# Forming the weight-quarter sums inside the feed-forward phase instead of beside the mixers

A Trainium2 kernel in Tile, reviewed for correctness before it was run.

## The reference

~~~python
import jax
import jax.numpy as jnp
from jax import lax
import numpy as np
D_MODEL = 1024
BATCH = 1
SEQ = 2048
DEPTH = 1
N_META = 16
D_MIX = D_MODEL
CONV_WIDTH = D_MIX // 4
HG_WIDTH = D_MIX // 2
HG_HEAD_DIM = 128
HG_HEADS = HG_WIDTH // HG_HEAD_DIM
POOL_WIDTH = D_MIX - CONV_WIDTH - HG_WIDTH
POOL_WINDOWS = (2, 4, 8, 16)
POOL_GROUPS = len(POOL_WINDOWS)
POOL_GROUP_DIM = POOL_WIDTH // POOL_GROUPS
SHORT_CONV_K = 3
FFN_CONV_K = 3
D_FF = 2816
CHUNK = 64
D_IN = 3 * CONV_WIDTH + 4 * HG_WIDTH + POOL_WIDTH
ALPHA = (2 * DEPTH) ** 0.25
BETA = (8 * DEPTH) ** -0.25
LN_EPS = 1e-5
RMS_EPS = 1e-6
F_FLOOR = 1e-30
SPLIT_SIZES = (CONV_WIDTH,) * 3 + (HG_WIDTH,) * 4 + (POOL_WIDTH,)
SPLIT_IDX = tuple(int(s) for s in np.cumsum(SPLIT_SIZES)[:-1])
kernel_name = "hymba_conv_hgrn2_pool_deepnorm"
def causal_dwconv(x, w, b=None):
    K = w.shape[-1]
    L = x.shape[1]
    xp = jnp.pad(x, ((0, 0), (K - 1, 0), (0, 0)))
    y = xp[:, 0:L, :] * w[:, 0]
    for k in range(1, K):
        y = y + xp[:, k:k + L, :] * w[:, k]
    if b is not None:
        y = y + b
    return y
def layer_norm(x, g, b):
    xf = x.astype(jnp.float32)
    mu = jnp.mean(xf, axis=-1, keepdims=True)
    var = jnp.mean(jnp.square(xf - mu), axis=-1, keepdims=True)
    return ((xf - mu) * lax.rsqrt(var + LN_EPS) * g + b).astype(x.dtype)
def short_conv_mixer(bg, cg, v, w_conv):
    return bg * causal_dwconv(cg * v, w_conv)
def multiscale_pool_mixer(v, w_pool, pool_scale):
    B, L, _ = v.shape
    vf = v.astype(jnp.float32)
    c = jnp.pad(jnp.cumsum(vf, axis=1), ((0, 0), (1, 0), (0, 0)))
    t = jnp.arange(L)
    outs = []
    for gi, win in enumerate(POOL_WINDOWS):
        lo, hi = gi * POOL_GROUP_DIM, (gi + 1) * POOL_GROUP_DIM
        cg = c[..., lo:hi]
        prev = jnp.pad(cg, ((0, 0), (win, 0), (0, 0)))[:, 1:L + 1]
        count = jnp.minimum(t + 1, win).astype(jnp.float32)[:, None]
        outs.append((cg[:, 1:] - prev) / count - vf[..., lo:hi])
    d = jnp.stack(outs, axis=2)
    y = jnp.einsum('blgc,gcd->blgd', d, w_pool).reshape(B, L, POOL_WIDTH)
    return (y * pool_scale).astype(v.dtype)
def hgrn2_mixer(q, fz, i, gz, lb, g_norm):
    B, L, _ = q.shape
    f32 = jnp.float32
    fz = fz.astype(f32)
    lb = lb.astype(f32)
    sig = jax.nn.sigmoid(fz)
    f = lb + (1.0 - lb) * sig
    log_f = jnp.log(jnp.maximum(f, F_FLOOR))
    k = (1.0 - lb) * (1.0 - sig)
    pad = CHUNK - N_META
    def to_chunks(a):
        a = jnp.pad(a.astype(f32), ((0, 0), (pad, 0), (0, 0)))
        n = a.shape[1] // CHUNK
        return a.reshape(B, n, CHUNK, HG_HEADS, HG_HEAD_DIM).transpose(1, 0, 3, 2, 4)
    qc = to_chunks(q.astype(f32) * (HG_HEAD_DIM ** -0.5))
    kc, ic, gc = to_chunks(k), to_chunks(i), to_chunks(log_f)
    mask = jnp.tril(jnp.ones((CHUNK, CHUNK), dtype=bool))[:, :, None]
    def step(S, xs):
        qb, kb, ib, gb = xs
        G = jnp.cumsum(gb, axis=2)
        o_inter = jnp.einsum('bhtd,bhde->bhte', qb * jnp.exp(G), S)
        diff = G[:, :, :, None, :] - G[:, :, None, :, :]
        decay = jnp.where(mask, jnp.exp(jnp.where(mask, diff, 0.0)), 0.0)
        A = jnp.einsum('bhtd,bhsd,bhtsd->bhts', qb, kb, decay)
        o_intra = jnp.einsum('bhts,bhse->bhte', A, ib)
        G_last = G[:, :, -1:, :]
        S_new = jnp.exp(G_last[:, :, 0, :, None]) * S + jnp.einsum(
            'bhsd,bhse->bhde', kb * jnp.exp(G_last - G), ib)
        return S_new, o_inter + o_intra
    S0 = jnp.zeros((B, HG_HEADS, HG_HEAD_DIM, HG_HEAD_DIM), f32)
    _, o = lax.scan(step, S0, (qc, kc, ic, gc))
    o = o.transpose(1, 0, 3, 2, 4).reshape(B, -1, HG_HEADS, HG_HEAD_DIM)[:, pad:]
    o = o * lax.rsqrt(jnp.mean(jnp.square(o), axis=-1, keepdims=True) + RMS_EPS) * g_norm
    o = o * jax.nn.silu(gz.astype(f32).reshape(B, L, HG_HEADS, HG_HEAD_DIM))
    return o.reshape(B, L, HG_WIDTH).astype(q.dtype)
def hybrid_layer(x, lb, w_in, w_conv, w_pool, pool_scale, hg_norm_g, w_o, ln1_g, ln1_b,
                 w_up, w_ffn_conv, b_ffn_conv, w_down, ln2_g, ln2_b):
    h = x @ w_in
    cb, cc, cv, hq, hf, hi, hgate, pv = jnp.split(h, SPLIT_IDX, axis=-1)
    y_conv = short_conv_mixer(cb, cc, cv, w_conv)
    y_hg = hgrn2_mixer(hq, hf, hi, hgate, lb, hg_norm_g)
    y_pool = multiscale_pool_mixer(pv, w_pool, pool_scale)
    mix = jnp.concatenate([y_conv, y_hg, y_pool], axis=-1) @ w_o
    x = layer_norm(ALPHA * x + mix, ln1_g, ln1_b)
    u = causal_dwconv(x @ w_up, w_ffn_conv, b_ffn_conv)
    gate, val = jnp.split(u, 2, axis=-1)
    ffn = (jax.nn.silu(gate) * val) @ w_down
    return layer_norm(ALPHA * x + ffn, ln2_g, ln2_b)
def setup_inputs(seed: int = 0) -> dict:
    key = jax.random.key(seed)
    ks = jax.random.split(key, 17)
    f32 = jnp.float32
    def nrm(k, shape):
        return jax.random.normal(k, shape, f32)
    col_scale = jnp.concatenate([
        jnp.ones((2 * CONV_WIDTH,), f32), jnp.full((CONV_WIDTH,), BETA, f32),
        jnp.ones((2 * HG_WIDTH,), f32), jnp.full((HG_WIDTH,), BETA, f32),
        jnp.ones((HG_WIDTH,), f32), jnp.full((POOL_WIDTH,), BETA, f32)])
    return {
        'x': nrm(ks[0], (BATCH, SEQ, D_MODEL)),
        'meta_tokens': nrm(ks[1], (N_META, D_MODEL)),
        'hg_lower_bounds': 0.1 * nrm(ks[2], (DEPTH, HG_WIDTH)),
        'w_in': nrm(ks[3], (DEPTH, D_MODEL, D_IN)) * (D_MODEL ** -0.5) * col_scale,
        'w_conv': nrm(ks[4], (DEPTH, CONV_WIDTH, SHORT_CONV_K)) * (SHORT_CONV_K ** -0.5),
        'w_pool': nrm(ks[5], (DEPTH, POOL_GROUPS, POOL_GROUP_DIM, POOL_GROUP_DIM)) * (POOL_GROUP_DIM ** -0.5),
        'pool_scale': 1.0 + 0.02 * nrm(ks[6], (DEPTH, POOL_WIDTH)),
        'hg_norm_g': 1.0 + 0.02 * nrm(ks[7], (DEPTH, HG_HEAD_DIM)),
        'w_o': nrm(ks[8], (DEPTH, D_MIX, D_MODEL)) * (D_MIX ** -0.5) * BETA,
        'ln1_g': 1.0 + 0.02 * nrm(ks[9], (DEPTH, D_MODEL)),
        'ln1_b': 0.02 * nrm(ks[10], (DEPTH, D_MODEL)),
        'w_up': nrm(ks[11], (DEPTH, D_MODEL, 2 * D_FF)) * (D_MODEL ** -0.5),
        'w_ffn_conv': nrm(ks[12], (DEPTH, 2 * D_FF, FFN_CONV_K)) * (FFN_CONV_K ** -0.5),
        'b_ffn_conv': 0.02 * nrm(ks[13], (DEPTH, 2 * D_FF)),
        'w_down': nrm(ks[14], (DEPTH, D_FF, D_MODEL)) * (D_FF ** -0.5) * BETA,
        'ln2_g': 1.0 + 0.02 * nrm(ks[15], (DEPTH, D_MODEL)),
        'ln2_b': 0.02 * nrm(ks[16], (DEPTH, D_MODEL)),
    }
def reference(x, meta_tokens, hg_lower_bounds, w_in, w_conv, w_pool, pool_scale, hg_norm_g,
              w_o, ln1_g, ln1_b, w_up, w_ffn_conv, b_ffn_conv, w_down, ln2_g, ln2_b):
    B = x.shape[0]
    meta = jnp.broadcast_to(meta_tokens[None].astype(x.dtype), (B, N_META, D_MODEL))
    h = jnp.concatenate([meta, x], axis=1)
    p = jax.nn.softmax(hg_lower_bounds.astype(jnp.float32), axis=0)
    lbs = jnp.cumsum(p, axis=0) - p[0]
    for l in range(DEPTH):
        h = hybrid_layer(h, lbs[l], w_in[l], w_conv[l], w_pool[l], pool_scale[l], hg_norm_g[l],
                         w_o[l], ln1_g[l], ln1_b[l], w_up[l], w_ffn_conv[l], b_ffn_conv[l],
                         w_down[l], ln2_g[l], ln2_b[l])
    return h[:, N_META:]
_first_inputs = setup_inputs
def setup_inputs(seed=0):
    import zlib
    import numpy as np
    out = dict(_first_inputs(seed))
    spreads = {}
    factors = {'meta_tokens': 6.655,
     'pool_scale': 8.0,
     'hg_norm_g': 8.0,
     'ln1_g': 2.728,
     'ln1_b': 2.792,
     'b_ffn_conv': 6.836,
     'ln2_g': 2.862,
     'ln2_b': 2.858}
    for name, (base, spread) in spreads.items():
        noise = np.random.default_rng([zlib.crc32(name.encode()), seed]).standard_normal(out[name].shape)
        drawn = base * np.exp(spread * noise) if base else spread * noise
        out[name] = jnp.asarray(drawn.astype(out[name].dtype))
    for name, factor in factors.items():
        out[name] = (out[name] * factor).astype(out[name].dtype)
    return out
_narrow_inputs = setup_inputs
def setup_inputs(seed=0):
    out = dict(_narrow_inputs(seed))
    wider = {'pool_scale': 5.3, 'hg_norm_g': 3.29, 'ln2_g': 3.22, 'ln2_b': 3.22}
    for name, times in wider.items():
        mean = out[name].mean()
        out[name] = (mean + times * (out[name] - mean)).astype(out[name].dtype)
    return out
_drawn_inputs = setup_inputs
def setup_inputs(seed=0):
    import zlib
    import numpy as np
    out = dict(_drawn_inputs(seed))
    spreads = {}
    factors = {}
    for name, (base, spread) in spreads.items():
        noise = np.random.default_rng([zlib.crc32(name.encode()), seed]).standard_normal(out[name].shape)
        drawn = base * np.exp(spread * noise) if base else spread * noise
        out[name] = jnp.asarray(drawn.astype(out[name].dtype))
    for name, factor in factors.items():
        out[name] = (out[name] * factor).astype(out[name].dtype)
    return out
~~~

## The kernel before

This version passed the check below.

Parts that the change does not touch are left out, as marked.

~~~python
import math
from collections import deque
from contextlib import ExitStack
from itertools import chain
import concourse.bass as bass
import concourse.tile as tile
from concourse import mybir
from concourse.masks import make_identity
F32 = mybir.dt.float32
F32R = mybir.dt.float32r
U32 = mybir.dt.uint32
AF = mybir.ActivationFunctionType
ALU = mybir.AluOpType
PSUM = bass.MemoryType.PSUM
DRAM = bass.MemoryType.DRAM
P = 128
D = 1024
KT = D // P
SEQ = 2048
NM = 16
TOT = SEQ + NM
NB = 4
TB = SEQ // NB
TT = TB // P
WC = NM + TB
FF = 2816
FT = FF // P
NH = 4
HG = NH * P
T_CB, T_CC, T_CV, T_Q, T_F, T_PV = 0, 2, 4, 6, 10, 14
POOL_WINDOWS = (2, 4, 8, 16)
LEVELS = (2, 4, 8, 16, 32, 64)
ALPHA = 2.0 ** 0.25
LN_EPS = 1e-5
RMS_EPS = 1e-6
F_FLOOR = 1e-30
WORK = 9
AHEAD = 1000
BEHIND = 300
PACE = 1.0
UB = 2
UT = SEQ // UB
HK = FT // 2
XW = 514
W_OPS = ("a11", "s2", "a12", "s1", "s3", "s4", "a22")
X_OPS = ("b11", "t2", "b21", "t1", "t3", "b22", "t4")
def bcast_rows(row, n):
    return bass.AP(row.tensor, row.offset, [[0, n], row.ap[-1]])
class Common:
    def __init__(self, ctx, tc):
        self.tc, self.nc = tc, tc.nc
        nc = self.nc
        self.const = ctx.enter_context(tc.tile_pool(name="const", bufs=1))
        self.small = ctx.enter_context(tc.tile_pool(name="small", bufs=2))
        self.ps = ctx.enter_context(tc.tile_pool(name="ps", bufs=8, space=PSUM))
        self.raws = ctx.enter_context(tc.tile_pool(name="raw", bufs=4, side="right"))
        self.ident = self.const.tile([P, P], F32, name="ident")
        make_identity(nc, self.ident)
        one = self.const.tile([P, 1], F32, name="one")
        nc.vector.memset(one, 1.0)
        self.eps = self.const.tile([P, 2], F32, name="eps")
        nc.scalar.mul(self.eps[:, 0:1], one, LN_EPS)
        nc.scalar.mul(self.eps[:, 1:2], one, RMS_EPS)
    def open_out(self, ctx):
        act = ctx.enter_context(self.tc.tile_pool(name="cat", bufs=1, side="right"))
        self.wpool = ctx.enter_context(self.tc.tile_pool(name="w", bufs=3, side="right"))
        self.rows = ctx.enter_context(self.tc.tile_pool(name="rows", bufs=6, side="right"))
        self.out_const = act
        self.cat_hi = [act.tile([P, WC], F32R, name=f"chi{k}") for k in range(KT)]
        self.cat_lo = [act.tile([P, WC], F32R, name=f"clo{k}") for k in range(KT)]
    def open_in(self, ctx):
        act = ctx.enter_context(self.tc.tile_pool(name="act", bufs=1))
        self.xT_hi = [act.tile([P, WC], F32R, name=f"xhi{k}") for k in range(KT)]
        self.xT_lo = [act.tile([P, WC], F32R, name=f"xlo{k}") for k in range(KT)]
    def bank(self):
        return self.ps.tile([P, 512], F32, tag="bank", name="bank")
    def wide_row(self):
        return self.rows.tile([P, 4 * (UT // 4 + 2)], F32, tag="row", name="row")
    def row_tile(self):
        return self.wide_row()[:, 0:D]
    def raw_tile(self):
        return self.raws.tile([P, 1024], F32, tag="raw", name="raw")
# ... lines 83 to 90 left out
    def load_unit(self, src):
# ... lines 92 to 94 left out
        for g in range(2):
            with self.tc.high_priority(offset=AHEAD):
                hi = self.wpool.tile([P, 512], F32R, tag="w_hi", name="w_hi")
                lo = self.wpool.tile([P, 512], F32R, tag="w_lo", name="w_lo")
                self.split(hi, lo, raw[:, g * 512:(g + 1) * 512])
            yield g, hi, lo
    def cols_proj(self, unit, pieces):
# ... lines 102 to 109 left out
        return [(u, c, n) for (c, n), u in zip(pieces, banks)]
    def rows_proj(self, a_hi, a_lo, units, tiles, fill=None):
        banks = [self.bank() for _ in tiles]
        kt = len(a_hi)
# ... lines 114 to 124 left out
    def take_columns(self, src, first):
        for k in range(KT):
# ... lines 127 to 129 left out
            if k == 0 and first is not None:
                early = self.small.tile([P, KT * NM], F32, tag="early", name="early", bufs=1)
# ... lines 132 to 136 left out
    def load_norm(self, pool, g, b):
        self.g_sb = pool.tile([P, D], F32, tag="ln_g", name="ln_g")
        self.nc.gpsimd.dma_start(self.g_sb, bcast_rows(g, P))
        self.b_sb = pool.tile([P, D], F32, tag="ln_b", name="ln_b")
# ... lines 141 to 144 left out
    def norm_rows(self, tiles, n):
        nc = self.nc
        mv = self.small.tile([P, TT, 2], F32, tag="ln_mv", name="ln_mv")
        for t, r in enumerate(tiles):
            st = self.small.tile([P, 2, 6], F32, tag="ln_st", name="ln_st")
# ... lines 150 to 152 left out
        rs = self.small.tile([P, TT], F32, tag="ln_rs", name="ln_rs")
# ... lines 154 to 160 left out
class Mixers:
    def __init__(self, ctx, cm, lower, w_feat, w_rows, w_conv, w_pool, pool_scale, norm_g, w_o, x, xT, meta,
# ... lines 163 to 169 left out
        cpool = ctx.enter_context(tc.tile_pool(name="m_const", bufs=1))
        self.ipool = ctx.enter_context(tc.tile_pool(name="m_i", bufs=5))
        self.hpool = ctx.enter_context(tc.tile_pool(name="m_h", bufs=1))
        self.ng = cpool.tile([P, P], F32, name="ng")
        nc.gpsimd.dma_start(self.ng, bcast_rows(norm_g, P))
        self.ctaps = cpool.tile([P, 2, 3], F32, name="ctaps")
        nc.gpsimd.dma_start(self.ctaps, w_conv)
        self.pscale = cpool.tile([P, 2], F32, name="pscale")
        nc.gpsimd.dma_start(self.pscale, pool_scale)
        self.wp = cpool.tile([P, 2, P], F32, name="wp")
# ... lines 180 to 185 left out
        self.cnt = cpool.tile([P, 2, NM], F32, name="cnt")
# ... lines 187 to 194 left out
        self.a_buf = [cpool.tile([P, TT, P], F32, name=f"a{i}") for i in range(2)]
        self.a_meta = cpool.tile([NM, NM], F32, name="a_meta")
        for t in self.a_buf + [self.a_meta]:
            nc.vector.memset(t, 0.0)
        self.inv = cpool.tile([P, WC], F32, name="inv")
        nc.vector.memset(self.inv, 1.0)
        self.state = [cpool.tile([P, P], F32, name=f"state{h}") for h in range(NH)]
        self.chalo = [cpool.tile([P, 2], F32, name=f"chalo{m}") for m in range(2)]
        self.phalo = [cpool.tile([P, NM], F32, name=f"phalo{m}") for m in range(2)]
    def lower_bounds(self, pool, lower):
        nc = self.nc
        depth = lower.shape[2]
        z = pool.tile([P, NH, depth], F32, name="lb_z")
        nc.gpsimd.dma_start(z, lower)
        m = pool.tile([P, NH], F32, name="lb_m")
# ... lines 210 to 215 left out
        p0 = pool.tile([P, NH], F32, name="lb_p0")
        nc.vector.tensor_mul(p0, z[:, :, 0], m)
        self.lb = pool.tile([P, NH], F32, name="lb")
        nc.vector.tensor_sub(self.lb, p0, p0)
        self.oml = pool.tile([P, NH], F32, name="oml")
        nc.vector.tensor_scalar(self.oml, self.lb, -1.0, 1.0, op0=ALU.mult, op1=ALU.add)
        self.noml = pool.tile([P, NH], F32, name="noml")
        nc.vector.tensor_scalar(self.noml, self.oml, -1.0, None, op0=ALU.mult)
    def level_masks(self, pool):
        nc = self.nc
        self.masks = {}
        for h in (1, 2, 4, 8, 16):
            mk = pool.tile([P, P], F32, name=f"mask{h}")
# ... lines 229 to 253 left out
    def values(self, b, fill):
        vals = []
        for u, c, n in (yield from self.cm.rows_proj(self.cm.xT_hi, self.cm.xT_lo, self.w_rows[0],
                                                     self.row_tiles(b), fill)):
            t = self.ipool.tile([P, HG], F32, tag="val", name="val")
# ... lines 259 to 261 left out
    def gates(self, b, gates):
        for u, c, n in (yield from self.cm.rows_proj(self.cm.xT_hi, self.cm.xT_lo, self.w_rows[1],
                                                     self.row_tiles(b))):
            t = self.ipool.tile([P, HG], F32, tag="gate", name="gate")
# ... lines 266 to 270 left out
    def wide(self, tag, bufs):
        return self.hpool.tile([P, WC], F32, tag=tag, name=tag, bufs=bufs)
# ... lines 273 to 287 left out
    def head(self, b, h, q, k, pre, vals, gates, sums, outs):
# ... lines 289 to 325 left out
        for w in LEVELS:
            sl = slice(0 if b == 0 and w < NM else NM, WC)
            M = self.wide("work", WORK)
# ... lines 329 to 345 left out
        state = self.state[h]
        ogm = None
        if b == 0:
            pm = bank()
            nc.tensor.transpose(pm[0:NM, 0:P], kG[:, 0:NM], cm.ident)
            km = self.hpool.tile([P, P], F32, tag="km", name="km")
            nc.scalar.copy(km[0:NM], pm[0:NM, 0:P])
        pt = bank()
        for t, c in enumerate(main):
            nc.tensor.transpose(pt[:, t * P:(t + 1) * P], kG[:, c:c + P], cm.ident)
        kT = self.hpool.tile([P, TT * P], F32, tag="kT", name="kT")
# ... lines 357 to 366 left out
        st = self.hpool.tile([P, TT, P], F32, tag="st", name="st")
        nc.scalar.copy(st[:, 0, :], state)
        for t in range(TT):
            nc.vector.scalar_tensor_tensor(
                st[:, t + 1, :] if t + 1 < TT else state, in0=st[:, t, :],
                scalar=pre[:, main[t] + P - 1:main[t] + P], in1=pk[:, t * P:(t + 1) * P],
                op0=ALU.mult, op1=ALU.add)
        yield 1
        gt = [g[:, hc] for g in gates[:TT]]
        assert len(gt) == TT
        if b == 0:
            pm = bank()
            mm(pm[0:NM, 0:P], lhsT=Am, rhs=vals[TT][0:NM, hc], start=True, stop=True)
            ogm = self.hpool.tile([P, P], F32, tag="ogm", name="ogm", bufs=NH)
            sq = self.hpool.tile([P, P], F32, tag="sq", name="sq")
            nc.scalar.activation(sq[0:NM], pm[0:NM, 0:P], AF.Square, accum_out=sums[0:NM, h, TT:TT + 1])
            nc.vector.tensor_mul(ogm[0:NM], pm[0:NM, 0:P], gates[TT][0:NM, hc])
        po = bank()
        for t, c in enumerate(main):
            ot = po[:, t * P:(t + 1) * P]
            mm(ot, lhsT=qG[:, c:c + P], rhs=st[:, t, :], start=True, stop=False)
            mm(ot, lhsT=A[:, t, :], rhs=vt[t], start=False, stop=True)
        og = self.hpool.tile([P, TT, P], F32, tag="og", name="og", bufs=NH)
        for t in range(TT):
            sq = self.hpool.tile([P, P], F32, tag="sq", name="sq")
            nc.scalar.activation(sq, po[:, t * P:(t + 1) * P], AF.Square, accum_out=sums[:, h, t:t + 1])
            nc.vector.tensor_mul(og[:, t, :], po[:, t * P:(t + 1) * P], gt[t])
        outs.append((og, ogm))
    def finish(self, b, outs, sums):
        nc, cm = self.nc, self.cm
        rs = self.hpool.tile([P, NH, TT + 1], F32, tag="rs", name="rs", bufs=2)
        nc.scalar.activation(rs, sums, AF.Sqrt, scale=1.0 / P, bias=cm.eps[:, 1:2])
        nc.vector.reciprocal(rs, rs)
        yield 4
        for h, (og, ogm) in enumerate(outs):
            hi, lo = cm.cat_hi[2 + h], cm.cat_lo[2 + h]
            nc.vector.tensor_mul(og, og, rs[:, h, 0:TT].unsqueeze(2).to_broadcast([P, TT, P]))
# ... lines 404 to 407 left out
            if b == 0:
                nc.vector.tensor_scalar(ogm[0:NM], ogm[0:NM], rs[0:NM, h, TT:TT + 1], None, op0=ALU.mult)
                pm = cm.bank()
                nc.tensor.transpose(pm[:, 0:NM], ogm[0:NM], cm.ident[0:NM, 0:NM])
# ... lines 412 to 436 left out
    def pool_tile(self, b, m):
        nc, cm, s = self.nc, self.cm, self.span(b)
        H, W = NM, NM + WC
        def buf(name):
            return self.hpool.tile([P, W], F32, tag="cp", name=name, bufs=4)
        v = buf("pv")
        if b == 0:
            nc.gpsimd.memset(v[:, 0:H], 0.0)
            start = 0
        else:
            nc.gpsimd.tensor_copy(v[:, H:2 * H], self.phalo[m])
            start = H
# ... lines 449 to 452 left out
        prev, width = v, 1
        for gi, win in enumerate(POOL_WINDOWS[:2 * m + 2]):
            start += width
            hs = slice(0 if gi <= 2 * m else 64, P)
            cur = buf("pw")
            nc.gpsimd.tensor_add(cur[hs, start:W], prev[hs, start:W], prev[hs, start - width:W - width])
            if gi >= 2 * m:
                r = slice((gi - 2 * m) * 64, (gi - 2 * m + 1) * 64)
                nc.vector.scalar_tensor_tensor(
                    d[r, s], in0=cur[r, H + s.start:W], scalar=1.0 / win, in1=v[r, H + s.start:W],
# ... lines 463 to 466 left out
            prev, width = cur, win
        self.pooled.append((b, m, d))
    def pool_maps(self):
        nc, cm = self.nc, self.cm
# ... lines 471 to 480 left out
    def out_proj(self, b, half, res):
        nc, cm = self.nc, self.cm
        tiles = self.row_tiles(b)
        if half == 0:
            for c, n in tiles:
                r = cm.row_tile()
                t0 = b * TB + c - NM
                nc.scalar.dma_start(r[0:n], self.meta if n == NM else self.x[t0:t0 + n, :])
                res.append(r)
        nn = slice(half * 512, (half + 1) * 512)
        prod = yield from cm.rows_proj(cm.cat_hi, cm.cat_lo, self.w_o[half], tiles)
        for (u, c, n), r in zip(prod, res):
            nc.vector.scalar_tensor_tensor(r[0:n, nn], in0=r[0:n, nn], scalar=ALPHA, in1=u[0:n],
                                           op0=ALU.mult, op1=ALU.add)
        if half == 1:
# ... lines 496 to 498 left out
            for (c, n), r in zip(tiles, res):
                (nc.scalar if b + 1 < NB else nc.sync).dma_start(self.x1[b * TB + c:b * TB + c + n, :], r[0:n])
    def run(self, pending):
        cm = self.cm
        for b in range(NB):
            fill = cm.take_columns(self.xT[b], self.metaT if b == 0 else None)
            sums = self.hpool.tile([P, NH, TT + 1], F32, tag="sums", name="sums", bufs=2)
            self.nc.gpsimd.memset(sums, 1.0)
            outs, gates, res = [], [], []
            vals = yield from self.values(b, fill)
            for h in range(NH):
                q, k, pre = yield from self.head_inputs(b, h)
                pending.append(self.head(b, h, q, k, pre, vals, gates, sums, outs))
                if h == 0:
                    if b == 0:
# ... lines 514 to 517 left out
                if h == 2 and b > 0:
                    yield from self.out_proj(b - 1, 1, res)
            pending.append(self.finish(b, outs, sums))
            side = self.columns(b - 2) if b >= 2 else iter(())
            for _ in self.pool_and_conv(b):
                yield
                next(side, None)
            yield from side
    def pool_and_conv(self, b):
        for m in range(2):
# ... lines 528 to 534 left out
    def columns(self, b, tile=None):
        nc, cm = self.nc, self.cm
        tile = tile or (lambda: cm.row_tile()[:, 0:TB])
        r0 = NM + b * TB
        def load(k):
            xs = tile().rearrange("p (t c) -> p t c", t=TT)
            nc.sync.dma_start(xs, self.x1[r0:r0 + TB, k * P:(k + 1) * P].rearrange("(t p) c -> p t c", p=P))
            return xs
        if b == 0:
            xe = cm.row_tile()
            nc.sync.dma_start(xe[0:2], self.x1[r0 - 2:r0, :])
        ahead = load(0)
        yield
        for k in range(KT):
            xs = ahead
            if k + 1 < KT:
                ahead = load(k + 1)
            out = tile()
            pt = cm.bank()
# ... lines 554 to 557 left out
            if b == 0 and k == 0:
                ye = cm.small.tile([P, KT, 2], F32, tag="y_early", name="y_early", bufs=1)
                pe = cm.bank()
                for i in range(KT):
                    nc.tensor.transpose(pe[:, 2 * i:2 * i + 2], xe[0:2, i * P:(i + 1) * P], cm.ident[0:2, 0:2])
                nc.scalar.copy(ye, pe[:, 0:2 * KT].rearrange("p (k c) -> p k c", c=2))
                nc.scalar.dma_start(cm.x1T[:, :, 0:2].rearrange("k p c -> p k c"), ye)
            yield
class Ffn:
    def __init__(self, ctx, cm, dpool, sums, x1, w_up, w_conv, b_conv, w_down, out):
        self.cm, self.nc, self.tc = cm, cm.nc, cm.tc
        nc, tc = cm.nc, cm.tc
        self.x1, self.out = x1, out
        self.w_up, self.w_dn = w_up, w_down
        self.s_up, self.s_dn = sums
        pool = ctx.enter_context(tc.tile_pool(name="f_const", bufs=1, reuse_waits="tile"))
        self.taps = pool.tile([P, 2 * FT, 3], F32, name="f_taps")
        nc.gpsimd.dma_start(self.taps, w_conv)
        self.bias = pool.tile([P, 2 * FT], F32, name="f_bias")
        nc.gpsimd.dma_start(self.bias, b_conv)
        self.halo = pool.tile([P, 2 * FT, 2], F32, name="f_halo")
        self.x_dram = [None] + [dpool.tile([7, P, 4 * UT // 2], F32, name=f"x_ops{b}") for b in range(1, UB)]
        self.a_dram = [dpool.tile([7, P, HK * UT // 2], F32, name=f"a_ops{b}") for b in range(UB)]
# ... lines 581 to 584 left out
    def open_x(self, ctx):
        pool = ctx.enter_context(self.tc.tile_pool(name="f_x", bufs=1, reuse_waits="tile"))
        self.x_hi = {o: [pool.tile([P, XW], F32R, name=f"x{o}h{k}") for k in range(4)] for o in X_OPS}
        self.x_lo = {o: [pool.tile([P, XW], F32R, name=f"x{o}l{k}") for k in range(4)] for o in X_OPS}
    def columns(self, b, k):
        if b == 0:
            raw = self.cm.wide_row()
            self.nc.sync.dma_start(raw[:, 0:UT + 2], self.cm.x1T[k, :, 0:UT + 2])
            return [[raw[:, o1:o1 + w], raw[:, o2:o2 + w]] for o1, o2, w, _ in self.groups(0)]
        h = UT // 2
        raw = [self.piece() for _ in range(2)]
        for i, r in enumerate(raw):
            c = 2 + b * UT + i * h
            self.nc.sync.dma_start(r, self.cm.x1T[k, :, c:c + h])
        return [raw]
    def prepare(self, b):
        nc, cm = self.nc, self.cm
        for k in range(4):
            ra, rb = self.columns(b, k), self.columns(b, k + 4)
            for (_, _, w, at), (b11, b12), (b21, b22) in zip(self.groups(b), ra, rb):
                if b == 0:
                    t = self.cm.wide_row()[:, 0:4 * w].rearrange("p (i c) -> p i c", i=4)
                else:
                    t = self.a_tile()
                t1, t2, t3, t4 = (t[:, i, :] for i in range(4))
# ... lines 610 to 613 left out
                ops = {"b11": b11, "b21": b21, "b22": b22, "t1": t1, "t2": t2, "t3": t3, "t4": t4}
                for i, o in enumerate(X_OPS):
                    if b == 0:
                        cm.split(self.x_hi[o][k][:, at:at + w], self.x_lo[o][k][:, at:at + w], ops[o])
                    else:
                        nc.sync.dma_start(self.x_dram[b][i, :, k * w:(k + 1) * w], ops[o])
            yield
    def fetch(self, b):
        h = UT // 2
        for i, o in enumerate(X_OPS):
            if i == 0:
                whole = self.a_tile()
                self.nc.sync.dma_start(whole, self.x_dram[b][i].rearrange("p (k c) -> p k c", k=4))
                yield from ((o, k, whole[:, k, :]) for k in range(4))
                continue
            for k in range(4):
                raw = self.piece()
                self.nc.sync.dma_start(raw, self.x_dram[b][i, :, k * h:(k + 1) * h])
                yield o, k, raw
    def take(self, b):
# ... lines 634 to 636 left out
        def done(o):
            for _ in range(4):
# ... lines 639 to 641 left out
                self.nc.scalar.copy(hi, raw)
                eng = self.nc.gpsimd if k == 3 else self.nc.vector
                eng.tensor_sub(lo, raw, hi.bitcast(F32))
                ready.extend(x for x in (next(loads, None),) if x)
        return done
    def pool(self, ctx, name, bufs, side="left"):
        return ctx.enter_context(self.tc.tile_pool(name=name, bufs=bufs, side=side, reuse_waits="tile"))
    def open_sums(self, ctx):
        self.spool = self.pool(ctx, "f_s", 2)
    def open_weights(self, ctx):
        self.wpool = self.pool(ctx, "f_w", 4, "right")
    def open_up(self, ctx):
        self.ypool = self.pool(ctx, "f_y", 1)
        self.upool = self.pool(ctx, "f_u", 1)
    def y_tile(self, name):
        return self.ypool.tile([P, UT + 2], F32, tag="yv", name=name, bufs=3)
    def a_tile(self):
        return self.ypool.tile([P, 4, UT // 2], F32, tag="a_t", name="a_t", bufs=1)
    def piece(self):
        return self.ypool.tile([P, UT // 2], F32, tag="piece", name="piece", bufs=4)
    def wide_split(self, src):
        hi = self.wpool.tile([P, 1024], F32R, tag="w_hi", name="w_hi")
        lo = self.wpool.tile([P, 1024], F32R, tag="w_lo", name="w_lo")
        n = src.shape[1]
        self.cm.split(hi[:, 0:n], lo[:, 0:n], src)
        return hi, lo
    def load_pair(self, j):
        nc = self.nc
        with self.tc.high_priority(offset=AHEAD):
            wa, wv = self.cm.raw_tile(), self.cm.raw_tile()
            sa, sb = (self.spool.tile([P, 1024], F32, tag="s", name="s") for _ in range(2))
            nc.sync.dma_start(wa, self.w_up[j])
            nc.sync.dma_start(sa, self.s_up[j, :, 0:1024])
            nc.sync.dma_start(sb, self.s_up[j, :, 1024:])
            nc.sync.dma_start(wv[:, 512:], self.w_up[FT + j, :, 512:])
        return wa, wv, sa, sb
    def split_a22(self, wv):
        h = 512
        hi = self.spool.tile([P, h], F32R, tag="a22_hi", name="a22_hi", bufs=1)
        lo = self.spool.tile([P, h], F32R, tag="a22_lo", name="a22_lo", bufs=1)
        self.cm.split(hi, lo, wv[:, h:])
        return hi, lo
    def begin(self):
        wa, wv, sa, sb = self.load_pair(0)
        hi, lo = (self.cm.row_tile().bitcast(F32R) for _ in range(2))
        self.cm.split(hi, lo, wa)
        return (hi, lo), self.split_a22(wv), sa, sb
    def weights(self, wa, wv, sa, sb):
        h = 512
        with self.tc.high_priority(offset=AHEAD):
            a1 = wa if isinstance(wa, tuple) else self.wide_split(wa)
            s24 = self.wide_split(sa)
            s31 = self.wide_split(sb)
            a22 = wv if isinstance(wv, tuple) else self.split_a22(wv)
        half = [slice(0, h), slice(h, 2 * h)]
        ops = {"a11": (a1, 0), "a12": (a1, 1), "s2": (s24, 0), "s4": (s24, 1), "s3": (s31, 0), "s1": (s31, 1)}
        return {o: (p[0][:, half[i]], p[1][:, half[i]]) for o, (p, i) in ops.items()} | {"a22": a22}
    def product(self, banks, w, o, groups, first):
        mm = self.nc.tensor.matmul
        w_hi, w_lo = w
        for k in range(4):
            kc = slice(k * P, (k + 1) * P)
            for i, (wp, xp) in enumerate(((w_hi, self.x_hi), (w_hi, self.x_lo), (w_lo, self.x_hi))):
                for (_, _, n, at), u in zip(groups, banks):
                    start = first and k == 0 and i == 0
                    mm(u[:, 0:n], lhsT=wp[:, kc], rhs=xp[o][k][:, at:at + n], start=start,
                       stop=k == 3 and i == 2, skip_group_check=True)
    def up_pair(self, b, j, begun=None, done=lambda o: None):
        nc, cm = self.nc, self.cm
        groups = self.groups(b)
        w = self.weights(*(begun or self.load_pair(j)))
        U = self.upool.tile([P, XW], F32, tag="u", name="u", bufs=1)
        cg = self.upool.tile([P, UT + 2], F32, tag="cg", name="cg", bufs=1)
        cv = self.upool.tile([P, UT + 2], F32, tag="cv", name="cv", bufs=1)
        if b:
            nc.gpsimd.tensor_copy(cg[:, 0:2], self.halo[:, j, :])
            nc.gpsimd.tensor_copy(cv[:, 0:2], self.halo[:, FT + j, :])
        def each(banks):
            for g, (o1, o2, n, at) in enumerate(groups):
                skip = 2 if b == 0 and g == 0 else 0
                yield (banks[g], U[:, at:at + n], n, slice(o1, o1 + n), slice(o2 + skip, o2 + n), skip)
        def banks():
            return [cm.bank() for _ in groups]
        X = banks()
        self.product(X, w["a11"], "b11", groups, True)
        for u, U_, n, _, _, _ in each(X):
            nc.scalar.copy(U_, u[:, 0:n])
        done("b11")
        Y = banks()
# ... lines 731 to 733 left out
        done("t2")
        self.product(X, w["a12"], "b21", groups, False)
        for u, U_, n, c1, _, _ in each(X):
            nc.scalar.copy(cg[:, c1], u[:, 0:n])
        done("b21")
        A = banks()
# ... lines 740 to 743 left out
        B = banks()
# ... lines 745 to 751 left out
        done("b22")
        self.product(B, w["a22"], "t4", groups, False)
        for u, U_, n, c1, _, _ in each(B):
            nc.vector.tensor_add(cv[:, c1], U_, u[:, 0:n])
        done("t4")
        if b + 1 < UB:
            nc.gpsimd.tensor_copy(self.halo[:, j, :], cg[:, UT:UT + 2])
            nc.gpsimd.tensor_copy(self.halo[:, FT + j, :], cv[:, UT:UT + 2])
        yg = self.upool.tile([P, UT], F32, tag="yg", name="yg", bufs=1)
        yv = self.y_tile("yv")[:, 0:UT]
        for y, c, i in ((yg, cg, j), (yv, cv, FT + j)):
            nc.scalar.activation(y, c[:, 2:UT + 2], AF.Identity, bias=self.bias[:, i:i + 1],
                                 scale=self.taps[:, i, 2:3])
# ... lines 765 to 769 left out
        return yv
    def up(self, b, begun=None):
        nc = self.nc
        h = UT // 2
        for j in range(HK):
            ya = self.up_pair(b, j, begun if j == 0 else None)
            yield
            done = self.take(b + 1) if j + 1 == HK and b + 1 < UB else (lambda o: None)
            yb = self.up_pair(b, j + HK, None, done)
            t = self.a_tile()
            nc.gpsimd.tensor_sub(t[:, 1, :], ya[:, h:], ya[:, 0:h])
            nc.gpsimd.tensor_sub(t[:, 0, :], yb[:, h:], t[:, 1, :])
            nc.gpsimd.tensor_sub(t[:, 2, :], yb[:, h:], ya[:, h:])
            nc.gpsimd.tensor_sub(t[:, 3, :], yb[:, 0:h], t[:, 0, :])
            ops = {"b11": ya[:, 0:h], "b21": yb[:, 0:h], "b22": yb[:, h:], "t1": t[:, 1, :], "t2": t[:, 0, :],
                   "t3": t[:, 2, :], "t4": t[:, 3, :]}
            for i, o in enumerate(X_OPS):
                nc.sync.dma_start(self.a_dram[b][i, :, j * h:(j + 1) * h], ops[o])
            yield
    def open_down(self, ctx):
        self.dpool = self.pool(ctx, "d_r", 1)
    def source(self, o, b):
        if o[0] == "s":
            return self.s_dn[("s2", "s4", "s3", "s1").index(o)]
        return self.w_dn[int(o[1]) - 1, int(o[2]) - 1]
    def down_operand(self, src, c, n, early):
        with self.tc.high_priority(offset=AHEAD):
            raw = self.cm.raw_tile() if early else self.dpool.tile([P, 1024], F32, tag="d_raw", name="raw", bufs=8)
            self.nc.sync.dma_start(raw[:, 0:n], src[:, c:c + n])
            return self.wide_split(raw[:, 0:n])
    def down_product(self, b, p, banks, first):
        mm = self.nc.tensor.matmul
        for k0 in range(0, HK, 2):
            n = min(2, HK - k0)
            w = self.down_operand(self.source(W_OPS[p], b), k0 * 512, n * 512, b == 0 and p == 0)
            a = self.down_operand(self.a_dram[b][p], k0 * 512, n * 512, b == 0 and p == 0)
            for k in range(k0, k0 + n):
                kc = slice((k - k0) * 512, (k - k0 + 1) * 512)
                w_hi, w_lo = w[0][:, kc], w[1][:, kc]
                for u, bank in enumerate(banks):
                    uc = slice((k - k0) * 512 + u * P, (k - k0) * 512 + (u + 1) * P)
                    a_hi, a_lo = a[0][:, uc], a[1][:, uc]
                    for i, (x, y) in enumerate(((a_hi, w_hi), (a_hi, w_lo), (a_lo, w_hi))):
                        mm(bank, lhsT=x, rhs=y, start=first and k == 0 and i == 0, stop=k == HK - 1 and i == 2,
                           skip_group_check=True)
    def down(self, b):
# ... lines 816 to 819 left out
        for t in range(2 * nu):
            r = self.dpool.tile([P, D], F32, tag="row", name="row", bufs=2 * nu + 2)
            t0 = b * UT + t * P
            nc.sync.dma_start(r, self.x1[NM + t0:NM + t0 + P, :])
            nc.scalar.mul(r, r, ALPHA)
            rows.append(r)
        f1, f2 = slice(0, 512), slice(512, 1024)
        us = [self.dpool.tile([P, 512], F32, tag="du", name="du", bufs=nu + 2) for _ in range(nu)]
        def banks():
# ... lines 829 to 832 left out
        A = banks()
# ... lines 834 to 836 left out
        B = banks()
# ... lines 838 to 844 left out
        C = banks()
        self.down_product(b, 3, C, True)
        onto(1, f2, C)
        E = banks()
# ... lines 849 to 855 left out
        self.finish(b, rows[:nu], 0)
    def finish(self, b, rows, t0):
        self.cm.layer_norm(rows, P)
        for t, r in enumerate(rows):
            o = b * UT + (t0 + t) * P
            self.nc.scalar.dma_start(self.out[o:o + P, :], r)
def quarter_sums(nc, pool, w_up, w_down, s_up, s_down):
    n = 256
    todo = []
    for j in range(FT):
        a = w_up.rearrange("(f j) p (k c) -> j p f k c", f=2, k=2)[j]
        s = s_up[j].rearrange("p (i c) -> p i c", i=4)
        todo += [(a[:, :, :, c:c + n], s[:, :, c:c + n]) for c in (0, n)]
    for c in range(0, HK * 512, n):
        todo.append((w_down[:, :, :, c:c + n].rearrange("f k p c -> p f k c"),
                     s_down[:, :, c:c + n].rearrange("i p c -> p i c")))
    def load(a):
        q = pool.tile([P, 4, n], F32, tag="q", name="q")
        for f in range(2):
            nc.sync.dma_start(q[:, 2 * f:2 * f + 2, :], a[:, f])
        return q
    ahead = load(todo[0][0])
    for i, (_, s) in enumerate(todo):
        q = ahead
        a11, a12, a21, a22 = (q[:, i, :] for i in range(4))
        yield
        nc.gpsimd.tensor_add(a22, a21, a22)
        nc.gpsimd.tensor_sub(a21, a11, a21)
        nc.gpsimd.tensor_sub(a11, a22, a11)
        nc.gpsimd.tensor_sub(a12, a12, a11)
        if i + 1 < len(todo):
            ahead = load(todo[i + 1][0])
        yield
        nc.sync.dma_start(s, q)
def weave(main, side, rate):
    credit = 0.0
    for x in main:
        yield x
        credit += 1.0 / rate
        while credit >= 1:
            next(side, None)
            credit -= 1
def drive(main, pending):
    credit = 0.0
    for _ in main:
        credit = credit + PACE if pending else 0.0
        while pending and credit > 0:
            try:
                credit -= next(pending[0])
            except StopIteration:
                pending.popleft()
def finish_all(pending):
    for g in pending:
        for _ in g:
            pass
    pending.clear()
def hybrid_layer_kernel(tc, x, xT, meta_tokens, metaT, hg_lower_bounds, w_feat, w_rows, w_conv, w_pool, pool_scale,
                        hg_norm_g, w_o, ln1_g, ln1_b, w_up, w_ffn_conv, b_ffn_conv, w_down, ln2_g, ln2_b, out):
    nc = tc.nc
    with ExitStack() as ctx:
        dpool = ctx.enter_context(tc.tile_pool(name="dram", bufs=1, space=DRAM))
        x1 = dpool.tile([TOT, D], F32, name="x1")
        ctx.enter_context(tc.manual_schedule(engines={nc.tensor.engine}))
        cm = Common(ctx, tc)
        cm.x1T = dpool.tile([KT, P, 2 + SEQ], F32, name="x1T")
        sums = (dpool.tile([FT, P, 4 * 512], F32, name="s_up"), dpool.tile([4, P, HK * 512], F32, name="s_down"))
        pending = deque()
        with ExitStack() as wctx:
            xctx = ExitStack()
            with ExitStack() as octx:
                cm.open_out(octx)
                with ExitStack() as mctx:
                    cm.open_in(mctx)
                    spool = mctx.enter_context(tc.tile_pool(name="w_sums", bufs=2))
                    mix = Mixers(mctx, cm, hg_lower_bounds, w_feat, w_rows, w_conv, w_pool[0], pool_scale, hg_norm_g,
                                 w_o, x[0], xT, meta_tokens, metaT, (ln1_g, ln1_b), x1)
                    side = quarter_sums(nc, spool, w_up, w_down, *sums)
                    drive(weave(mix.run(pending), side, 2), pending)
                    finish_all([side])
                    finish_all(pending)
                ffn = Ffn(ctx, cm, dpool, sums, x1, w_up, w_ffn_conv, b_ffn_conv, w_down, out[0])
                ffn.open_x(xctx)
                ffn.open_sums(xctx)
                finish_all([ffn.prepare(0)])
                begun = ffn.begin()
                drive(mix.run_last(), pending)
            ffn.open_weights(wctx)
            with xctx:
                ffn.open_up(xctx)
                last = [mix.columns(b, ffn.piece) for b in (NB - 2, NB - 1)]
                side = chain([None], *last, ffn.prepare(1))
                for b in range(UB):
                    for _ in weave(ffn.up(b, begun if b == 0 else None), side, 0.5):
                        pass
            with ExitStack() as dctx:
                ffn.open_down(dctx)
                cm.load_norm(ffn.dpool, ln2_g, ln2_b)
                for b in range(UB):
                    ffn.down(b)
_OUTS = [((1, SEQ, D), 'float32')]
def lay_out(x, meta_tokens, hg_lower_bounds, w_in, w_conv, w_pool, pool_scale, hg_norm_g, w_o, ln1_g, ln1_b,
            w_up, w_ffn_conv, b_ffn_conv, w_down, ln2_g, ln2_b):
    def cols(w, tiles):
        return w.reshape(KT, P, tiles, P).transpose(2, 1, 0, 3).reshape(tiles, P, KT * P)
# ... lines 960 to 967 left out
    return {
# ... lines 969 to 971 left out
        'w_feat': feat[list(range(14)) + [22, 23]], 'w_rows': rows(w[:, 1792:2816]),
        'w_conv': w_conv[0].reshape(2, P, 3).transpose(1, 0, 2), 'w_pool': w_pool, 'pool_scale': pool_scale.reshape(2, P).T, 'hg_norm_g': hg_norm_g,
        'w_o': rows(w_o[0]), 'ln1_g': ln1_g, 'ln1_b': ln1_b, 'w_up': cols(w_up[0], 2 * FT),
        'w_ffn_conv': w_ffn_conv[0].reshape(2 * FT, P, 3).transpose(1, 0, 2),
        'b_ffn_conv': b_ffn_conv.reshape(2 * FT, P).T, 'w_down': quarters(w_down[0]),
        'ln2_g': ln2_g, 'ln2_b': ln2_b,
    }
def kernel(**inputs):
# ... lines 980 to 984 left out
    for name, a in lay_out(**{n: np.asarray(v) for n, v in inputs.items()}).items():
        a = np.ascontiguousarray(a)
        arrays[f"in_{name}_dram"] = a
        args.append(nc.dram_tensor(f"in_{name}_dram", a.shape, mybir.dt.from_np(a.dtype), kind="ExternalInput").ap())
    for i, (shape, dtype) in enumerate(_OUTS):
        dt = mybir.dt.from_np(np.dtype(dtype))
        args.append(nc.dram_tensor(f"out_{i}_dram", shape, dt, kind="ExternalOutput").ap())
    with tile.TileContext(nc) as tc:
        hybrid_layer_kernel(tc, *args)
    r = run_bass_kernel_spmd(nc, [arrays], core_ids=[0])
    got = tuple(r.results[0][f"out_{i}_dram"] for i in range(len(_OUTS)))
    return got[0]
~~~

## The change

The seven-product block scheme needs four sums of weight quarters (s1 to s4) for the up and the down projection. They used to be computed by a separate pass woven into the mixer phase, which loaded the weights an extra time. Now `load_pair` forms the up sums on GpSimd from weights it loads in the first half of the sequence, and stores them for the second half. `down_sums` forms the down sums in small pieces woven into the second up pass, so the mixer phase loses the extra traffic and the `w_sums` pool.

~~~diff
--- before.py
+++ after.py
@@ -563,14 +563,16 @@
                 nc.scalar.copy(ye, pe[:, 0:2 * KT].rearrange("p (k c) -> p k c", c=2))
                 nc.scalar.dma_start(cm.x1T[:, :, 0:2].rearrange("k p c -> p k c"), ye)
             yield
 class Ffn:
-    def __init__(self, ctx, cm, dpool, sums, x1, w_up, w_conv, b_conv, w_down, out):
+    def __init__(self, ctx, cm, dpool, x1, w_up, w_conv, b_conv, w_down, out):
         self.cm, self.nc, self.tc = cm, cm.nc, cm.tc
         nc, tc = cm.nc, cm.tc
         self.x1, self.out = x1, out
         self.w_up, self.w_dn = w_up, w_down
-        self.s_up, self.s_dn = sums
+        self.s_up = dpool.tile([FT, P, 4 * 512], F32, name="s_up")
+        self.s_dn = dpool.tile([4, P, HK * 512], F32, name="s_down")
+        self.store_sums = lambda: None
         pool = ctx.enter_context(tc.tile_pool(name="f_const", bufs=1, reuse_waits="tile"))
         self.taps = pool.tile([P, 2 * FT, 3], F32, name="f_taps")
         nc.gpsimd.dma_start(self.taps, w_conv)
         self.bias = pool.tile([P, 2 * FT], F32, name="f_bias")
@@ -664,26 +666,40 @@
         lo = self.wpool.tile([P, 1024], F32R, tag="w_lo", name="w_lo")
         n = src.shape[1]
         self.cm.split(hi[:, 0:n], lo[:, 0:n], src)
         return hi, lo
-    def load_pair(self, j):
+    def load_pair(self, b, j):
         nc = self.nc
+        h = 512
+        self.store_sums()
+        self.store_sums = lambda: None
         with self.tc.high_priority(offset=AHEAD):
             wa, wv = self.cm.raw_tile(), self.cm.raw_tile()
             sa, sb = (self.spool.tile([P, 1024], F32, tag="s", name="s") for _ in range(2))
             nc.sync.dma_start(wa, self.w_up[j])
-            nc.sync.dma_start(sa, self.s_up[j, :, 0:1024])
-            nc.sync.dma_start(sb, self.s_up[j, :, 1024:])
-            nc.sync.dma_start(wv[:, 512:], self.w_up[FT + j, :, 512:])
+            if b:
+                nc.sync.dma_start(sa, self.s_up[j, :, 0:2 * h])
+                nc.sync.dma_start(sb, self.s_up[j, :, 2 * h:])
+                nc.sync.dma_start(wv[:, h:], self.w_up[FT + j, :, h:])
+            else:
+                nc.sync.dma_start(wv, self.w_up[FT + j])
+                nc.gpsimd.tensor_add(sb[:, h:], wv[:, 0:h], wv[:, h:])
+                nc.gpsimd.tensor_sub(sa[:, 0:h], sb[:, h:], wa[:, 0:h])
+                nc.gpsimd.tensor_sub(sb[:, 0:h], wa[:, 0:h], wv[:, 0:h])
+                nc.gpsimd.tensor_sub(sa[:, h:], wa[:, h:], sa[:, 0:h])
+                def store():
+                    nc.sync.dma_start(self.s_up[j, :, 0:2 * h], sa)
+                    nc.sync.dma_start(self.s_up[j, :, 2 * h:], sb)
+                self.store_sums = store
         return wa, wv, sa, sb
     def split_a22(self, wv):
         h = 512
         hi = self.spool.tile([P, h], F32R, tag="a22_hi", name="a22_hi", bufs=1)
         lo = self.spool.tile([P, h], F32R, tag="a22_lo", name="a22_lo", bufs=1)
         self.cm.split(hi, lo, wv[:, h:])
         return hi, lo
     def begin(self):
-        wa, wv, sa, sb = self.load_pair(0)
+        wa, wv, sa, sb = self.load_pair(0, 0)
         hi, lo = (self.cm.row_tile().bitcast(F32R) for _ in range(2))
         self.cm.split(hi, lo, wa)
         return (hi, lo), self.split_a22(wv), sa, sb
     def weights(self, wa, wv, sa, sb):
@@ -708,9 +724,9 @@
                        stop=k == 3 and i == 2, skip_group_check=True)
     def up_pair(self, b, j, begun=None, done=lambda o: None):
         nc, cm = self.nc, self.cm
         groups = self.groups(b)
-        w = self.weights(*(begun or self.load_pair(j)))
+        w = self.weights(*(begun or self.load_pair(b, j)))
         U = self.upool.tile([P, XW], F32, tag="u", name="u", bufs=1)
         cg = self.upool.tile([P, UT + 2], F32, tag="cg", name="cg", bufs=1)
         cv = self.upool.tile([P, UT + 2], F32, tag="cv", name="cv", bufs=1)
         if b:
@@ -785,8 +801,25 @@
                    "t3": t[:, 2, :], "t4": t[:, 3, :]}
             for i, o in enumerate(X_OPS):
                 nc.sync.dma_start(self.a_dram[b][i, :, j * h:(j + 1) * h], ops[o])
             yield
+    def down_sums(self):
+        nc, n = self.nc, P
+        store = lambda: None
+        for k in range(HK * 512 // n):
+            kc = slice(k * n, (k + 1) * n)
+            q = self.piece().rearrange("p (i c) -> p i c", i=4)
+            for f in range(2):
+                nc.sync.dma_start(q[:, 2 * f:2 * f + 2, :], self.w_dn[f, :, :, kc].rearrange("k p c -> p k c"))
+            store()
+            yield
+            a11, a12, a21, a22 = (q[:, i, :] for i in range(4))
+            nc.gpsimd.tensor_add(a22, a21, a22)
+            nc.gpsimd.tensor_sub(a21, a11, a21)
+            nc.gpsimd.tensor_sub(a11, a22, a11)
+            nc.gpsimd.tensor_sub(a12, a12, a11)
+            store = lambda q=q, kc=kc: nc.sync.dma_start(self.s_dn[:, :, kc].rearrange("i p c -> p i c"), q)
+        store()
     def open_down(self, ctx):
         self.dpool = self.pool(ctx, "d_r", 1)
     def source(self, o, b):
         if o[0] == "s":
@@ -858,36 +891,8 @@
         self.cm.layer_norm(rows, P)
         for t, r in enumerate(rows):
             o = b * UT + (t0 + t) * P
             self.nc.scalar.dma_start(self.out[o:o + P, :], r)
-def quarter_sums(nc, pool, w_up, w_down, s_up, s_down):
-    n = 256
-    todo = []
-    for j in range(FT):
-        a = w_up.rearrange("(f j) p (k c) -> j p f k c", f=2, k=2)[j]
-        s = s_up[j].rearrange("p (i c) -> p i c", i=4)
-        todo += [(a[:, :, :, c:c + n], s[:, :, c:c + n]) for c in (0, n)]
-    for c in range(0, HK * 512, n):
-        todo.append((w_down[:, :, :, c:c + n].rearrange("f k p c -> p f k c"),
-                     s_down[:, :, c:c + n].rearrange("i p c -> p i c")))
-    def load(a):
-        q = pool.tile([P, 4, n], F32, tag="q", name="q")
-        for f in range(2):
-            nc.sync.dma_start(q[:, 2 * f:2 * f + 2, :], a[:, f])
-        return q
-    ahead = load(todo[0][0])
-    for i, (_, s) in enumerate(todo):
-        q = ahead
-        a11, a12, a21, a22 = (q[:, i, :] for i in range(4))
-        yield
-        nc.gpsimd.tensor_add(a22, a21, a22)
-        nc.gpsimd.tensor_sub(a21, a11, a21)
-        nc.gpsimd.tensor_sub(a11, a22, a11)
-        nc.gpsimd.tensor_sub(a12, a12, a11)
-        if i + 1 < len(todo):
-            ahead = load(todo[i + 1][0])
-        yield
-        nc.sync.dma_start(s, q)
 def weave(main, side, rate):
     credit = 0.0
     for x in main:
         yield x
@@ -917,24 +922,20 @@
         x1 = dpool.tile([TOT, D], F32, name="x1")
         ctx.enter_context(tc.manual_schedule(engines={nc.tensor.engine}))
         cm = Common(ctx, tc)
         cm.x1T = dpool.tile([KT, P, 2 + SEQ], F32, name="x1T")
-        sums = (dpool.tile([FT, P, 4 * 512], F32, name="s_up"), dpool.tile([4, P, HK * 512], F32, name="s_down"))
         pending = deque()
         with ExitStack() as wctx:
             xctx = ExitStack()
             with ExitStack() as octx:
                 cm.open_out(octx)
                 with ExitStack() as mctx:
                     cm.open_in(mctx)
-                    spool = mctx.enter_context(tc.tile_pool(name="w_sums", bufs=2))
                     mix = Mixers(mctx, cm, hg_lower_bounds, w_feat, w_rows, w_conv, w_pool[0], pool_scale, hg_norm_g,
                                  w_o, x[0], xT, meta_tokens, metaT, (ln1_g, ln1_b), x1)
-                    side = quarter_sums(nc, spool, w_up, w_down, *sums)
-                    drive(weave(mix.run(pending), side, 2), pending)
-                    finish_all([side])
+                    drive(mix.run(pending), pending)
                     finish_all(pending)
-                ffn = Ffn(ctx, cm, dpool, sums, x1, w_up, w_ffn_conv, b_ffn_conv, w_down, out[0])
+                ffn = Ffn(ctx, cm, dpool, x1, w_up, w_ffn_conv, b_ffn_conv, w_down, out[0])
                 ffn.open_x(xctx)
                 ffn.open_sums(xctx)
                 finish_all([ffn.prepare(0)])
                 begun = ffn.begin()
@@ -946,8 +947,9 @@
                 side = chain([None], *last, ffn.prepare(1))
                 for b in range(UB):
                     for _ in weave(ffn.up(b, begun if b == 0 else None), side, 0.5):
                         pass
+                    side = ffn.down_sums()
             with ExitStack() as dctx:
                 ffn.open_down(dctx)
                 cm.load_norm(ffn.dpool, ln2_g, ln2_b)
                 for b in range(UB):
~~~

## The check

The check is the build for the chip, then a run in the instruction-level simulator with its race detector on. The run must end, and the outputs must be finite and agree with the reference within bounds. The ways it can end:

A. it passes
B. a data race: two accesses to the same memory (SBUF, PSUM or DRAM) that nothing orders, a PSUM bank conflict among them
C. a semaphore race: a wait that different increments can meet, or an increment or clear that is not ordered with a wait and can change what the wait sees
D. deadlock or hang: instructions wait on each other for ever, whether the build finds the cycle, the simulator stops, or the run times out
E. NaN or inf turns up in an output or on the way
F. wrong values: finite, but they differ from the reference by more than the check allows
G. a read of memory that was never written or still holds another tile's data, or an access out of bounds
H. the build refuses the kernel: no space, an operand or instruction that the hardware rules do not allow, or a check of the builder such as low-precision accumulation
I. the chip stops the program with an error

## The review, before the run

**Up sums, algebra.** With `wa` = (a11, a12) and `wv` = (a21, a22), the new lines give `sb[:, h:]` = a21+a22 = s1, `sa[:, 0:h]` = s1−a11 = s2, `sb[:, 0:h]` = a11−a21 = s3 and `sa[:, h:]` = a12−s2 = s4. `weights` expects `sa` = (s2, s4) and `sb` = (s3, s1). Safe.

**Up sums, stores.** `store` closes over the `j`, `sa` and `sb` of its own call. The next `load_pair` runs it before creating new "s" tiles. Block 0 visits all 22 pairs, and the last closure (j = 21) runs at the start of `load_pair(1, 0)`. Every `s_up[j]` is therefore written before its block-1 load, and Tile tracks the DRAM tile. Safe.

**Slots of "s".** There are two buffers and one pair uses both. The next pair's first writes (`sb`, then `sa`) wait for the splits and the store of the previous pair. That store is traced earlier and does not depend on the new pair, so no cycle forms. High priority cannot overtake the slot release.

**Raw tiles.** Block 0 writes all of `wv`. Block 1 writes only `wv[:, h:]`, and `split_a22` reads only that half. Safe.

**SBUF space.** The `w_sums` pool goes away and no SBUF pool is added. `piece()` is [P, 512], which views as [P, 4, 128]. In block 1 only `down_sums` uses that tag. All 28 piece and whole-tile operands of `take(1)` are consumed by seven `done` calls of four inside `up(0)`.

**The block-0 side.** `chain([None], *last, prepare(1))` has 1+9+9+4 = 23 yields. `up(0)` yields 22 times at two steps each, giving 44 calls. It ends well before `take(1)`, so replacing `side` afterwards loses nothing.

**Down sums, layout.** The `2*f:2*f+2` placement and the order s2, s4, s3, s1 match the old pass and `source`. The in-place GpSimd order is unchanged. Safe.

**Down sums, trip count.** This place deserves the least trust. `range(HK * 512 // n)` is 11·512/128 = 44 trips, each with one `yield`. The arithmetic on a trip's `q` comes after the yield. Its store comes in the next trip, or in the final `store()` after the loop. Finishing the generator therefore takes 45 calls of `next`.

`up` yields twice per `j`, 22 times in all. `weave` with rate 0.5 adds exactly 2.0 credit per yield, so it makes exactly 44 calls. Call 44 finishes the sums of piece 42, loads piece 43, stores piece 42 and stops at the yield. The four GpSimd operations on piece 43 and the closing `store()` are never traced.

Nothing drains the generator afterwards. The old `finish_all([side])` was removed and has no counterpart. After the second block, `side = ffn.down_sums()` only replaces the suspended generator with another that never runs.

**Consequence.** `s_dn[:, :, 5504:5632]` is never written, for all four sums. `down_product` with `k0 = 10` reads `src[:, 5120:5632]`, first for p = 1 (s2). The last 128 columns come from unwritten DRAM, which the simulator fills with NaN. They pass through `wide_split` into the matmul's moving operand and reach 128 of a bank's 512 output columns. The sums are added into the output rows, and layer norm takes statistics over each row, so one bad column spoils all 1024. Tile has no write there to order the read against, so the build has nothing obvious to refuse.

**Races, semaphores, PSUM.** Tile inserts all ordering, no PSUM use changed, and the matmul order is the same.

The remaining doubt is whether the failure is reported as NaN or as a read of unwritten memory. The DMA only moves bytes, and NaN is what the later instructions see.

A 0.04, B 0.01, C 0.01, D 0.02, E 0.50, F 0.05, G 0.35, H 0.02, I 0.00

Forecast: E

## The result

The version produced NaN or inf.

~~~text
NonfiniteError: s_down_8231 has 16384 nan elements, 25%
~~~

## The repair

A later version passed the same check. Against the failing version:

~~~diff
--- before.py
+++ after.py
@@ -942,18 +942,19 @@
                 drive(mix.run_last(), pending)
             ffn.open_weights(wctx)
             with xctx:
                 ffn.open_up(xctx)
                 last = [mix.columns(b, ffn.piece) for b in (NB - 2, NB - 1)]
                 side = chain([None], *last, ffn.prepare(1))
                 for b in range(UB):
                     for _ in weave(ffn.up(b, begun if b == 0 else None), side, 0.5):
                         pass
+                    finish_all([side])
                     side = ffn.down_sums()
             with ExitStack() as dctx:
                 ffn.open_down(dctx)
                 cm.load_norm(ffn.dpool, ln2_g, ln2_b)
                 for b in range(UB):
                     ffn.down(b)
 _OUTS = [((1, SEQ, D), 'float32')]
 def lay_out(x, meta_tokens, hg_lower_bounds, w_in, w_conv, w_pool, pool_scale, hg_norm_g, w_o, ln1_g, ln1_b,
             w_up, w_ffn_conv, b_ffn_conv, w_down, ln2_g, ln2_b):
~~~

## Why

**The fault.** `down_sums` needs one more call of `next` than its driver makes. Each trip loads a piece, runs `store()` for the piece before, and stops at `yield`. The four GpSimd operations and the new `store` lambda come after that yield. The last piece is stored only by the `store()` behind the loop.

The loop runs `HK * 512 // n` = 11·512/128 = 44 trips, so call 45 is the one that completes it. `up` yields twice in each of its 11 trips, which makes 22 yields. `weave(..., side, 0.5)` adds 2.0 credit per yield, the last one included, so it makes exactly 44 calls. Call 44 forms the sums of piece 42, loads piece 43, stores piece 42 and suspends.

The sums of piece 43 and their store are therefore never traced. After the second block, `side = ffn.down_sums()` rebinds the name to a new generator whose body never starts. The change also removed the old `finish_all([side])`, which had run the earlier sums pass to its end whatever the counts were.

**From there to the message.** Columns 5504 to 5631 of all four parts of `s_dn` stay unwritten, and the simulator's DRAM holds NaN there. `down_product` steps `k0` by 2 up to 10, where `n = min(2, HK - k0)` is 1. `down_operand` then reads `src[:, 5120:5632]`, which is 128 × 512 = 65536 elements. The unwritten part is 128 × 128 = 16384 of them.

The message says "16384 nan elements, 25%", and 16384/65536 is 25%. Both numbers fit that one read of one of the four sums, and the tile named is `s_down`.

**The repair.** The added `finish_all([side])` stands after each block's weave and before the rebinding. After block 1 it makes the missing call: the sums of piece 43 are formed, the loop ends, and the closing `store()` writes the last 128 columns. It is still inside `with xctx`, so the pool behind `piece()` is open. `ffn.down` is traced later, so Tile sees the write before the read and can order the two.

This cures the fault, because the missing data is now computed and stored. It also removes the down sums' dependence on counts: a different piece width or rate would still end with a full drain. The block-0 chain still depends on the rate, because `take(1)` reads `x_dram[1]` inside `up(0)`, before this drain.

After block 0 the same line drains the chain of `columns` and `prepare(1)`. By the printed yields that chain needs about 24 calls and gets 44, so there it should add nothing. The line `side = ffn.down_sums()` is unchanged and still creates an unused generator after block 1, which is harmless.

**What is not settled.** The message names no instruction and no `k0`. The place of the read is inferred from the counts. Which of the four sums was read first is not shown either, since parts of `down` are left out.

## On a chip

Yes: the last 128 columns of all four down sums would be whatever bytes lay in that DRAM, so, unless those bytes happened to be right, the down products that use the sums would be wrong, and the layer norm's row statistics would spread the error over each row. This rests on the code; what such DRAM holds on a chip is not shown, and a finite result there would raise no complaint.

## The review in hindsight

The review found the fault and chose the right letter. The deciding step was counting both sides of the coroutine: "Finishing the generator therefore takes 45 calls of `next`" against "it makes exactly 44 calls". It also noticed that `finish_all([side])` had gone without a counterpart, and that rebinding `side` abandons the suspended generator.

The columns it named, `s_dn[:, :, 5504:5632]`, and the read `src[:, 5120:5632]` give, for one of the four sums, exactly the 16384 elements and 25% of the message.

One small flaw lies in how the failure would be reported. "The DMA only moves bytes, and NaN is what the later instructions see" places the report after the load, while the message names the DRAM tile `s_down` itself. The letter does not change.

## What to carry to other kernels

When work is woven into another loop as a generator, count the calls needed to reach its end, which is one more than its yields, against the calls the driver makes. A generator that defers its last store past the final yield loses that store if the driver stops at exactly the number of yields. When a change moves such a generator, check that a full drain still stands before the name is rebound and before its results are read.
